# A change to a kernel

A Trainium2 kernel in Tile. Each change is traced through the code before it is run; then its result is given, and at the end why.

## The inputs

From the reference program:

~~~python
D_MODEL = 2048
BATCH = 1
SEQ = 1024
DEPTH = 1
CHUNK = 64
MIX_WIDTH = D_MODEL
ATT_WIDTH = MIX_WIDTH // 2
HG_WIDTH = MIX_WIDTH - ATT_WIDTH
ATT_HEAD_DIM = 128
ATT_HEADS = ATT_WIDTH // ATT_HEAD_DIM
ATT_LEFT_CHUNKS = 8
ATT_BAND = ATT_LEFT_CHUNKS + 1
MAX_REL = 128
HG_EXPAND = 128
HG_HEADS = HG_WIDTH // HG_EXPAND
HG_KDIM = HG_EXPAND
HG_FDIM = HG_HEADS * HG_KDIM
HG_VDIM = HG_WIDTH // HG_HEADS
IN_SPLITS = (ATT_WIDTH, ATT_WIDTH, ATT_WIDTH, ATT_WIDTH, HG_FDIM, HG_FDIM, HG_WIDTH, HG_WIDTH)
IN_COLS = sum(IN_SPLITS)
EPS = 1e-6
kernel_name = "hymba_chunkattn_hgrn2_adaln_block"
_drawn_inputs = setup_inputs
def setup_inputs(seed: int = 0) -> dict:
    key = jax.random.key(seed)
    ks = jax.random.split(key, 16)
    D = D_MODEL
    f32 = jnp.float32
    nrm = lambda k, s: jax.random.normal(k, s, f32)
    return {
        "x": nrm(ks[0], (BATCH, SEQ, D)),
        "c": nrm(ks[1], (BATCH, D)),
        "norm_g": 1.0 + 0.1 * nrm(ks[2], (DEPTH, D)),
        "w_ada": nrm(ks[3], (DEPTH, D, 3 * D)) * D ** -0.5,
        "b_ada": 0.01 * nrm(ks[4], (DEPTH, 3 * D)),
        "w_in": nrm(ks[5], (DEPTH, D, IN_COLS)) * D ** -0.5,
        "q_norm_g": 1.0 + 0.1 * nrm(ks[6], (DEPTH, ATT_HEAD_DIM)),
        "k_norm_g": 1.0 + 0.1 * nrm(ks[7], (DEPTH, ATT_HEAD_DIM)),
        "rel_bias": 0.5 * nrm(ks[8], (DEPTH, ATT_HEADS, 2 * MAX_REL + 1)),
        "lower_bounds": nrm(ks[9], (DEPTH + 1, HG_FDIM)),
        "hg_norm_g": 1.0 + 0.1 * nrm(ks[10], (DEPTH, HG_VDIM)),
        "w_out": nrm(ks[11], (DEPTH, MIX_WIDTH, D)) * MIX_WIDTH ** -0.5,
    }
def setup_inputs(seed=0):
    import zlib
    import numpy as np
    out = dict(_drawn_inputs(seed))
    spreads = {}
    factors = {'b_ada': 5.985, 'q_norm_g': 8.0, 'k_norm_g': 8.0, 'rel_bias': 3.522, 'lower_bounds': 2.916}
    for name, (base, spread) in spreads.items():
        noise = np.random.default_rng([zlib.crc32(name.encode()), seed]).standard_normal(out[name].shape)
        drawn = base * np.exp(spread * noise) if base else spread * noise
        out[name] = __import__('jax').numpy.asarray(drawn.astype(out[name].dtype))
    for name, factor in factors.items():
        out[name] = (out[name] * factor).astype(out[name].dtype)
    return out
~~~

## The kernel

This version passes the check below. Parts that the changes do not touch are left out, as marked.

~~~python
from contextlib import ExitStack
import concourse.bass as bass
import concourse.tile as tile
from concourse import mybir
from concourse._compat import with_exitstack
F32 = mybir.dt.float32
F32R = mybir.dt.float32r
BF16 = mybir.dt.bfloat16
I32 = mybir.dt.int32
U8 = mybir.dt.uint8
AF = mybir.ActivationFunctionType
OP = mybir.AluOpType
AX = mybir.AxisListType
PSUM = bass.MemoryType.PSUM
DRAM = bass.MemoryType.DRAM
T = 1024
D = 2048
NT = T // 128
NK = D // 128
HW = 1024
NH = 8
# ... lines 22 to 42 left out
def act_cost(what, out, *ins, **kw):
    n = 0.1 + free_size(out) * 0.00084
    return n + 0.1 * (hasattr(kw.get("scale"), "shape") + hasattr(kw.get("bias"), "shape") + ("accum_out" in kw))
def pool_cost(what, out, *ins, **kw):
    return 0.25 + free_size(out) * (0.166 if kw.get("op") == OP.pow else 0.0024)
# ... lines 48 to 50 left out
class Engine:
    cur = None
    def __init__(self, eng, main, cost):
        self.eng, self.main, self.cost, self.free = eng, main, cost, 0.0
    def __getattr__(self, op):
        f = getattr(self.eng, op)
        def issue(*a, **kw):
            st = Engine.cur or self.main
            start = max(self.free, st.t if st is not self.main else self.main.t)
            self.free = start + self.cost(op, *a, **kw)
            if st is not self.main:
                st.t = self.free + 0.13
            if self.cost is pe_cost:
                self.main.t = self.free
            return f(*a, **kw)
        return issue
NEG = -1.0e30
# ... lines 68 to 75 stand in the diff
@with_exitstack
def tile_hymba(ctx, tc, x, c, norm_g, w_ada, b_ada, w_in, q_norm_g, k_norm_g, rel_bias,
               lower_bounds, hg_norm_g, w_out, out):
    nc = tc.nc
    x = x.rearrange("o t d -> (o t) d")
    out = out.rearrange("o t d -> (o t) d")
    w_ada = w_ada.rearrange("o d m -> (o d) m")
    w_in = w_in.rearrange("o d m -> (o d) m")
    w_out = w_out.rearrange("o d m -> (o d) m")
    wada_v = w_ada.rearrange("(k p) m -> p k m", p=128)
    win_v = w_in.rearrange("(k p) m -> p k m", p=128)
# ... lines 87 to 89 left out
    const = ctx.enter_context(tc.tile_pool(name="const", bufs=1))
    hp = ctx.enter_context(tc.tile_pool(name="hp", bufs=32))
    wp = ctx.enter_context(tc.tile_pool(name="wp", bufs=3))
    big = ctx.enter_context(tc.tile_pool(name="big", bufs=NBIG))
    sm = ctx.enter_context(tc.tile_pool(name="sm", bufs=1))
    pj = ctx.enter_context(tc.tile_pool(name="pj", bufs=4, space=PSUM))
    mx_ctx = tc.tile_pool(name="mx", bufs=1, space=PSUM)
    mx = mx_ctx.__enter__()
    dr = ctx.enter_context(tc.tile_pool(name="dr", bufs=1, space=DRAM))
    ctx.enter_context(tc.manual_schedule())
    main = Stream()
    V, A = Engine(nc.vector, main, dve_cost), Engine(nc.scalar, main, act_cost)
    P, PE = Engine(nc.gpsimd, main, pool_cost), Engine(nc.tensor, main, pe_cost)
    DMA = nc.sync
    def T4(name, shape=(128, 1024), dt=F32):
        return big.tile(list(shape), dt, tag="t4", name=name)
# ... lines 106 to 112 left out
    V.tensor_scalar(ident, jp, 0.0, None, op0=OP.is_equal)
# ... lines 114 to 125 left out
    rel = sm.tile([8, 257], F32, tag="PT", name="rel")
# ... lines 127 to 135 left out
    for half in range(2):
        for t in range(NT):
            xh.append(hp.tile([128, 1024], F32, tag="h", name=f"x{half}_{t}"))
# ... lines 139 to 142 left out
    def ada_steps(ks):
        nd = 8 // len(ks)
# ... lines 145 to 201 left out
    hhi, hlo = [], []
    def make_h(ks, p):
# ... lines 204 to 210 left out
        for k in ks:
            hhi.append(hp.tile([128, 1024], F32R, tag="h", name=f"hh{k}"))
            hlo.append(hp.tile([128, 1024], F32R, tag="h", name=f"hl{k}"))
# ... lines 214 to 236 left out
        p = pj.tile([128, 512], F32, tag="pj", name="xTp")
# ... lines 238 to 250 left out
    for t in range(NT):
# ... lines 252 to 255 left out
        if t == 6:
# ... lines 257 to 263 left out
            A.activation(cth, cols[:, R_C:R_C + 16], AF.Tanh, scale=0.5)
            V.scalar_tensor_tensor(cth, cth, 1.0, cols[:, R_C:R_C + 16], op0=OP.add, op1=OP.mult)
            V.tensor_scalar(cth, cth, 0.5, None, op0=OP.mult)
            V.tensor_copy(cact[:, :, 0], cth)
        for k, eng in FIRSTHALF.get(t, ()):
            x_transpose(0, k, V if eng else A)
    for k, eng in FIRSTHALF[8]:
        x_transpose(0, k, V if eng else A)
    x_scale(NT - 1)
    for k, eng in FIRSTHALF[9]:
        x_transpose(0, k, V if eng else A)
# ... lines 275 to 277 left out
        ks = groups[g]
        p = pm if g else psC[:, 1, :]
        for ds in ada_steps(ks):
            ada_part(ks, p, ds)
            ada_load()
            yield
        ada_cols(ks, p)
        make_h(ks, p)
        yield
# ... lines 287 to 295 stand in the diff
                runs, i = [], 0
                while i < len(cs):
                    j = i + 1
                    while j < len(cs) and cs[j] - cs[j - 1] == cs[i + 1] - cs[i]:
                        j += 1
                    runs.append((i, j, cs[i], cs[i + 1] - cs[i] if j > i + 1 else 128))
                    i = j
                for i, j, c0, step in runs:
                    if step == 128 and ks[-1] == ks[0] + len(ks) - 1:
                        DMA.dma_start(r[:, :, i * 128:j * 128], src[:, ks[0]:ks[-1] + 1, c0:c0 + (j - i) * 128])
                        continue
                    for d, k in enumerate(ks):
                        o = r[:, d, i * 128:j * 128]
                        if step == 128:
                            DMA.dma_start(o, src[:, k, c0:c0 + (j - i) * 128])
                        else:
                            b = src[:, k, :].rearrange("p (i c) -> p i c", c=HW)
                            b = b[:, c0 // HW:(c0 + step * (j - i - 1)) // HW + 1:step // HW, c0 % HW:c0 % HW + 128]
                            DMA.dma_start(o.rearrange("p (i c) -> p i c", c=128), b)
# ... lines 315 to 321 stand in the diff
                hi = wp.tile([128, 2, 256], F32R, tag="whi", name="whi")
                lo = wp.tile([128, 2, 256], F32R, tag="wlo", name="wlo")
                A.activation(hi, raw, AF.Copy)
                V.tensor_sub(lo, raw, hi.bitcast(F32))
                self.t[self.ns] = (hi, lo)
                self.ns += 1
        def get(self, n):
            self.split(n)
            return self.t[n]
    def nat_unit(o, ahi, alo, t, w, i, k, first):
        hi, lo = w
        ts = slice(t * 128, (t + 1) * 128)
        last = k == NK - 1
        PE.matmul(o, ahi[:, ts], hi[:, i, :], start=(k == 0 and first), stop=False, skip_group_check=True)
        PE.matmul(o, ahi[:, ts], lo[:, i, :], start=False, stop=False, skip_group_check=True)
        PE.matmul(o, alo[:, ts], hi[:, i, :], start=False, stop=last, skip_group_check=True)
    def wide_unit(o, ahi, alo, t, w, k):
        hi, lo = (a.rearrange("p a b -> p (a b)") for a in w)
        ts = slice(t * 128, (t + 1) * 128)
        PE.matmul(o, ahi[:, ts], hi, start=(k == 0), stop=False)
        PE.matmul(o, ahi[:, ts], lo, start=False, stop=False)
        PE.matmul(o, alo[:, ts], hi, start=False, stop=(k == NK - 1))
    def tr_unit(o, k, h, w, i, cs):
        hi, lo = w
        ts = slice(h * 512, (h + 1) * 512)
# ... lines 347 to 360 left out
    Amat = const.tile([128, 8, 128], F32, name="Amat")
# ... lines 362 to 371 left out
        V.tensor_scalar(la, la, 0.5, None, op0=OP.mult)
# ... lines 373 to 381 left out
        V.tensor_tensor(xs, xs, xt, op=OP.bitwise_xor)
        V.tensor_copy(xf, xs)
        V.tensor_scalar(up, jp, 0.0, None, op0=OP.is_ge)
        V.scalar_tensor_tensor(masks[:, 0, :], xf, 8.0, up, op0=OP.is_lt, op1=OP.mult)
        V.scalar_tensor_tensor(masks[:, 2, :], xf, 16.0, up, op0=OP.is_ge, op1=OP.mult)
        V.scalar_tensor_tensor(up, xf, 8.0, up, op0=OP.is_ge, op1=OP.mult)
# ... lines 388 to 390 left out
    done = set()
    active = []
    def spawn(gen):
        st = Stream()
        st.t = PE.free
        active.append((gen, st))
    def run_ready():
        again = True
        while again:
            again = False
            for e in list(active):
                gen, st = e
                if st.t + MARGIN > PE.free:
                    continue
                Engine.cur = st
                r = next(gen, "end")
                Engine.cur = main
                if r == "end":
                    active.remove(e)
                elif r is not None:
                    st.t = PE.free + 0.2
                    if r not in done:
                        continue
                again = True
    def need(flag):
# ... lines 416 to 426 stand in the diff
            evac_vi(sa, sh, ps[:, 256:512], t)
    def evac_z(st, ps, i):
        if i == 0:
            st["z"] = T4("z")
# ... lines 431 to 436 stand in the diff
        def half(b):
            n = st["qk"][b]
            ss = sm.tile([128, 4, 2], F32, tag="qkss", name="qkss", bufs=2)
            for t in range(4):
                for j in range(2):
                    A.activation(junk, n[:, t, j * 128:(j + 1) * 128], AF.Square, accum_out=ss[:, t, j:j + 1])
                if t % 2:
                    yield
            r = rstd(ss.rearrange("p a b -> p (a b)"), 8, "qkr")
            yield
            if h and b == 0:
                yield from need(("att", h - 1))
            nonlocal qhi, qlo, khi, klo, nb
            if b == 0:
                nb = sm.tile([128, 256], F32, tag="nb", name="nb")
                DMA.dma_start(nb, bass.AP(tensor=rdr.tensor, offset=rdr.offset + h * 384, ap=[[1, 128], [1, 256]]))
# ... lines 453 to 456 left out
            for j in range(2):
                for t in range(4):
                    PE.transpose(p[:, (4 * j + t) * 128:(4 * j + t + 1) * 128], n[:, 2 * t + j, :], ident)
# ... lines 460 to 471 left out
        for i in range(NT):
# ... lines 473 to 475 left out
            j0 = max(0, i - 4)
            n = i - j0 + 1
            w = n * 128
            while "gb" in done:
                wait(0.3)
# ... lines 481 to 496 left out
            for o, a, e in parts:
                ks = slice(j0 * 128 + a, j0 * 128 + e)
                o = p[:, o:o + e - a]
                PE.matmul(o, qhi[:, qs], khi[:, ks], start=True, stop=False)
                PE.matmul(o, qhi[:, qs], klo[:, ks], start=False, stop=False)
                PE.matmul(o, qlo[:, qs], khi[:, ks], start=False, stop=True)
# ... lines 503 to 505 left out
            V.tensor_reduce(m[:, 0:1], S, axis=AX.XY if w == 640 else AX.X, op=OP.max, negate=True)
            A.activation(Pv, S, AF.Exp, bias=m[:, 0:1], accum_out=m[:, 1:2])
            V.reciprocal(m[:, 2:3], m[:, 1:2])
            V.tensor_scalar(Pt[:, 0:w], Pt[:, 0:w], m[:, 2:3], None, op0=OP.mult)
            yield
            for j in range(n):
                PE.transpose(p[:, j * 128:(j + 1) * 128], Pt[:, j * 128:(j + 1) * 128], ident)
            PT = sm.tile([128, 640], F32, tag="PT", name="PT")
            A.activation(PT[:, 0:w], p[:, 0:w], AF.Copy)
            yield
            if i == 6:
                yield from need(("v", h))
            if i == 0:
# ... lines 519 to 531 stand in the diff
    O = {}
    OA = {}
    def half_tile(j):
        if j % 2 == 0:
            OA["half"] = hp.tile([128, 1024], F32, tag="h", name="oah")
        return OA["half"][:, (j % 2) * 512:(j % 2) * 512 + 512]
    def out_sums(j, a11, a12, a21, a22):
        y = hp.tile([128, 1024], F32, tag="h", name="oay")
        a7 = half_tile(j)
# ... lines 541 to 548 left out
    def finish(kt, oT, direct):
        if direct:
            O[kt] = oT
            if len(O) == 2:
                a, b = O[NH - 1], O[2 * NH - 1]
                out_sums(NH - 1, a[:, 0:512], b[:, 0:512], a[:, 512:1024], b[:, 512:1024])
        else:
            DMA.dma_start(odr[slot[kt]], oT)
    def hg_evac_qf(h, st):
        st["Q"], st["K"], st["F"] = T4("hgQ"), T4("hgK"), T4("hgF")
    def hg_bank_q(st, ps, i):
        q = st["Q"][:, i * 512:(i + 1) * 512]
        A.activation(q, ps, AF.Tanh, scale=0.5)
        V.scalar_tensor_tensor(q, q, 1.0, ps, op0=OP.add, op1=OP.mult)
    def hg_bank_f(st, ps, i):
# ... lines 564 to 569 stand in the diff
        V.tensor_scalar(F, F, la[:, h:h + 1], lb[:, h:h + 1], op0=OP.mult, op1=OP.add)
        yield
        V.tensor_scalar(F, F, FMIN, None, op0=OP.max)
        yield
        Dt, Rt = T4("hgD"), T4("hgR")
        ti = sm.tile([128, 256], F32, tag="hgT", name="hgT", bufs=2)
        d8, f8, q8, k8, r8 = (a.rearrange("p (n j) -> p n j", j=8) for a in (Dt, F, Q, K, Rt))
        V.tensor_copy(d8[:, :, 2:5:2], f8[:, :, 3:5])
        V.tensor_mul(d8[:, :, 1:6:4], d8[:, :, 2:5:2], f8[:, :, 2:6:3])
# ... lines 579 to 603 left out
        def level(p, w):
            for n in range(8):
                for a in range(0, 128, w):
                    s = slice(n * 128 + a, n * 128 + a + w)
                    PE.matmul(p[a:a + w, n, a:a + w], K[:, s], Q[:, s], start=True, stop=True,
                              skip_group_check=True, tile_position=(0, a))
# ... lines 610 to 623 left out
        for l in range(3, 7):
# ... lines 625 to 628 left out
            elif l == 5:
                for n in range(8):
                    for a in (0, 64):
                        PE.matmul(p[a:a + 32, n, a + 32:a + 64], K[:, n * 128 + a:n * 128 + a + 32],
                                  Q[:, n * 128 + a + 32:n * 128 + a + 64], start=True, stop=True,
                                  skip_group_check=True, tile_position=(0, a))
                yield
            else:
                for n in range(8):
                    PE.matmul(p[0:64, n, 64:128], K[:, n * 128:n * 128 + 64],
                              Q[:, n * 128 + 64:n * 128 + 128], start=True, stop=True,
                              skip_group_check=True, tile_position=(0, 0))
# ... lines 641 to 644 left out
            for buf, mine, other in ((Q, 1, 0), (K, 0, 1)):
# ... lines 646 to 653 left out
            elif l == 6:
                take(2, p)
            yield
        dec = lev
        pk = MH("kT_")
        for n in range(7):
            PE.transpose(pk[:, n * 128:(n + 1) * 128], K[:, n * 128:(n + 1) * 128], ident)
        KN = T4("hgKN", (128, 8, 128))
        A.activation(KN.rearrange("p a b -> p (a b)")[:, :896], pk[:, :896], AF.Copy)
        yield
        yield from need(("v", NH + h))
# ... lines 665 to 682 stand in the diff
                      skip_group_check=True)
        ss = sm.tile([128, 8], F32, tag="hgss", name="hgss", bufs=2)
        junk = sm.tile([128, 128], BF16, tag="junk", name="junk", bufs=2)
        for n in range(8):
            A.activation(junk, po[:, n, :], AF.Square, accum_out=ss[:, n:n + 1])
            if n % 2:
                yield
        r = rstd(ss, 8, "hgr")
        yield
        on = T4("hgon", (128, 8, 128))
        V.tensor_mul(on, po, r.unsqueeze(2).to_broadcast([128, 8, 128]))
        yield
        pt = MH("hgoT")
        for n in range(8):
# ... lines 697 to 707 stand in the diff
        def load(n):
            g, j, d = steps[n]
            c0 = 2 * D + g * 1024 + j * 512
            DMA.dma_start(w2[:, n % 2, :], wada_v[:, d, c0:c0 + 512])
        load(0)
        load(1)
        for n, (g, j, d) in enumerate(steps):
            Engine.cur.t = max(Engine.cur.t, PE.free) + GATEPACE
            yield
            if j == d == 0:
                acc = T4("gacc")
            a, w, cc = acc[:, j * 512:(j + 1) * 512], w2[:, n % 2, :], cth[:, d:d + 1]
            if d == 0:
                V.tensor_scalar(a, w, cc, None, op0=OP.mult)
            else:
                V.scalar_tensor_tensor(a, w, cc, a, op0=OP.mult, op1=OP.add)
            if n + 2 < len(steps):
                load(n + 2)
            if j == 1 and d == 8:
                row = T4("brow", (1, 1024))
                DMA.dma_start(row, b_ada[:, 2 * D + g * 1024:2 * D + (g + 1) * 1024])
            if j == 1 and d == NK - 1:
                yield
                V.tensor_add(acc[0:1, :], acc[0:1, :], row)
                DMA.dma_start(gdr[g], acc)
        wait(10.0)
        yield
        yield from wout_gen()
    def wout_gen():
        for q in range(2):
            a, hi, lo = T4("gl"), T4("ghi", dt=F32R), T4("glo", dt=F32R)
            DMA.dma_start(a, gdr[q])
            wait(8.0)
            yield
            A.activation(hi, a, AF.Copy)
            V.tensor_sub(lo, a, hi.bitcast(F32))
            wait(5.0)
            yield
            while "ma" in done:
                wait(0.3)
                yield
            p = MA("gb")
            for s in (slice(0, 512), slice(512, 1024)):
                PE.matmul(p[:, s], onesr.to_broadcast([128, 128]), hi[:, s], start=True, stop=False)
                PE.matmul(p[:, s], onesr.to_broadcast([128, 128]), lo[:, s], start=False, stop=True)
            gate = T4("gateb")
            A.activation(gate, p, AF.Copy)
            done.add("gb")
# ... lines 756 to 765 stand in the diff
                yield
                for r in (r1, r2):
                    for i in range(2):
                        yield from idle()
                        V.tensor_mul(r[:, i, :], r[:, i, :], gate[:, i, :])
                        yield
                b11, b12, b21, b22 = r1[:, 0, :], r1[:, 1, :], r2[:, 0, :], r2[:, 1, :]
                for ma, mb, fa, fb in ((1, 3, (V.tensor_add, b11, b22), (V.tensor_sub, b12, b22)),
                                       (4, 6, (V.tensor_sub, b21, b11), (V.tensor_add, b11, b12))):
                    o = T4("wos", (128, 2, 512))
                    yield from idle()
                    fa[0](o[:, 0, :], *fa[1:])
                    yield from idle()
                    fb[0](o[:, 1, :], *fb[1:])
                    wait(2.0)
                    yield
                    DMA.dma_start(wdr[q, ma - 1, j], o[:, 0, :])
                    DMA.dma_start(wdr[q, mb - 1, j], o[:, 1, :])
                    if ma == 1:
                        DMA.dma_start(wdr[q, 1, j], b11)
                        DMA.dma_start(wdr[q, 4, j], b22)
                yield from idle()
                V.tensor_add(b21, b21, b22)
# ... lines 789 to 797 stand in the diff
    def b_(h, *blocks):
# ... lines 799 to 804 stand in the diff
    for h in range(NH):
        order += [h, NH + h]
    slot = {kt: i for i, kt in enumerate(order)}
    specs, first = [], {}
# ... lines 809 to 814 stand in the diff
            cs = b_(s[1], 4, 5) if s[0] == "qf" else b_(s[1], 3, 7)
            for k in range(0, NK, 2):
                specs.append((win_v, (k, k + 1), cs))
# ... lines 818 to 823 stand in the diff
    W.dma(1)
    W.dma(3)
    m = mod(0)
    for k in range(NK):
        if k in (2, 4, 8, 12, 13)[:4]:
            next(m)
        if k == (2, 4, 8, 12, 13)[4]:
            W.split(0)
            next(m)
        x_transpose(1, k, A if k % 2 else V)
    bank = [pj.tile([128, 512], F32, tag="pj", name="pjn") for _ in range(4)]
    bank += [psB[:, 0, :], psB[:, 1, :], psC[:, 0, :], psC[:, 1, 0:256]]
    rrev = sm.tile([8, 384], F32, tag="P", name="rrev")
    V.memset(rrev, 0.0)
    V.tensor_scalar(rrev[:, 0:256], rel[:, 1:257], rel[:, 256:257], None, op0=OP.subtract)
# ... lines 839 to 846 stand in the diff
        units = [(k, t) for k in ks for t in ((7, 4, 5, 6, 0, 1, 2, 3) if m else (7, 6, 5, 4, 0, 1, 2, 3))]
        for u, (k, t) in enumerate(units):
            if u in at:
                next(m)
            w = W.get(k)
            if t < 7:
                wide_unit(bank[t], hhi[k], hlo[k], t, w, k)
            else:
                nat_unit(bank[7], hhi[k], hlo[k], 7, w, 0, k, True)
            if t == 5 and k < NK - 1:
                W.split(k + 1)
                W.dma(k + 4)
            if t == 1 and k == NK - 2:
                W.split(k + 2)
                W.dma(k + 5)
            if k == NK - 1:
                for t_ in {6: (7, 6), 4: (5, 4)}.get(t, (t,) if t < 4 else ()):
                    evac_all(st, st_hg[0], bank[t_], t_)
    done.add(("qk", 0))
    spawn(att_mix(0, st, False))
    spawn(tables())
# ... lines 868 to 882 left out
    def right_dma(n):
        for i in range(len(raws), min(n + 1, len(steps))):
            q, m, j = steps[i]
            raws[i] = wp.tile([128, 512], F32, tag="wraw", name="wraw", bufs=4)
            DMA.dma_start(raws[i], wdr[q, m - 1, j])
    def right_split(n):
        right_dma(n)
        for i in range(len(wsp), min(n + 1, len(steps))):
            hi = wp.tile([128, 512], F32R, tag="whi", name="whi")
            lo = wp.tile([128, 512], F32R, tag="wlo", name="wlo")
            A.activation(hi, raws[i], AF.Copy)
            V.tensor_sub(lo, raws[i], hi.bitcast(F32))
            wsp[i] = (hi, lo)
    def left_split(n):
        for i in range(len(asp), min(n + 1, len(steps))):
            _, m, j = steps[i]
            while j not in OA:
                PE.free += 0.5
                run_ready()
            hl = T4("ahl", (128, 2, 512), F32R)
            A.activation(hl[:, 0, :], OA[j][m], AF.Copy)
            V.tensor_sub(hl[:, 1, :], OA[j][m], hl[:, 0, :].bitcast(F32))
            asp[i] = hl
    later, stores = None, []
# ... lines 907 to 916 stand in the diff
                n = first[sl] + k
# ... lines 918 to 923 stand in the diff
                    if k == NK - 1:
                        evac_all(sa, sh, ps[u], 4 * half + u)
                    run_ready()
            if half == 0:
                spawn(att_mix(h, sa, h == NH - 1))
            else:
                done.update((("qk", h), ("v", h), ("v", NH + h)))
        else:
            if sl == slices[0]:
                rest = MH("rest", (128, 256))
            for kk in range(8):
                n = first[sl] + kk * (2 if sl == slices[0] else 1)
                w = W.get(n)
                last = kk == 7
                if last:
                    done.add("edge")
                for u in range(4):
                    ahead(n, u)
                    if sl == slices[-1] and u == (kk < 7) and kk >= 1:
                        reload_o(kk - 1)
                        if kk >= 6:
# ... lines 945 to 950 stand in the diff
                        run_ready()
                    if last:
                        if kind == "qf":
                            if u == 0:
                                hg_evac_qf(h, sh)
                            (hg_bank_q if b == 0 else hg_bank_f)(sh, ps[u], hf)
                        else:
                            evac_z((sa, sh)[b], ps[u], hf)
                        run_ready()
                if sl == slices[0]:
                    w = W.get(n + 1)
                    ahead(n + 1, 0)
                    for k in (2 * kk, 2 * kk + 1):
                        nat_unit(rest, hhi[k], hlo[k], 7, w, k % 2, k, True)
                        run_ready()
# ... lines 966 to 973 stand in the diff
                done.add(("z", h))
        run_ready()
    xs = {}
    def load_x(i, q, r, c, u):
        t, c0 = 4 * (r - 1) + u, q * 1024 + (c - 1) * 512
        xs[i] = T4("xs", (128, 512))
        DMA.dma_start(xs[i], x_v[:, t, c0:c0 + 512])
    def store(q, r, c, u, y):
        t, c0 = 4 * (r - 1) + u, q * 1024 + (c - 1) * 512
        DMA.dma_start(out_v[:, t, c0:c0 + 512], y)
    def finals(q, C):
        todo = [("22", u) for u in range(4)] + [(k_, u) for u in range(4) for k_ in ("v+", "v-", "21", "12", "11")]
        need_x = [e for e in todo if e[0] in BLOCK]
        late = []
# ... lines 988 to 990 left out
        for k_, u in todo:
            yield
            v = C["v"][u]
            if k_ == "v+":
                V.tensor_add(v, v, C["21"][u])
            elif k_ == "v-":
# ... lines 997 to 1013 left out
    banks = [[pj.tile([128, 512], F32, tag="pj", name="pjo") for _ in range(4)], None]
    n = 0
    sums = (None for j in range(NH) for _ in more_sums(j))
    for q in range(2):
        C = {}
        for m, s_, fresh in CHAIN:
            if s_ == 1 and banks[1] is None:
                mx_ctx.__exit__(None, None, None)
                po_ = ctx.enter_context(tc.tile_pool(name="po", bufs=4, space=PSUM))
                banks[1] = [po_.tile([128, 512], F32, tag="po", name="po") for _ in range(4)]
            for j in range(NH):
                for u in range(4):
# ... lines 1026 to 1034 left out
                    ts = slice(u * 128, (u + 1) * 128)
                    first, last = fresh and j == 0, j == NH - 1
# ... lines 1037 to 1042 left out
                    if last:
# ... lines 1044 to 1049 left out
                        elif m in (4, 5):
                            k_ = {4: "21", 5: "12"}[m]
# ... lines 1052 to 1082 left out
def kernel(**inputs):
# ... lines 1084 to 1090 left out
    for name in _INS:
        a = _np.ascontiguousarray(inputs[name])
        arrays[f"in_{name}_dram"] = a
        args.append(nc.dram_tensor(f"in_{name}_dram", a.shape, _mybir.dt.from_np(a.dtype), kind="ExternalInput").ap())
    for i, (shape, dtype) in enumerate(_OUTS):
        dt = _mybir.dt.from_np(_np.dtype(dtype))
        args.append(nc.dram_tensor(f"out_{i}_dram", shape, dt, kind="ExternalOutput").ap())
# ... lines 1098 to 1101 left out
~~~

## The check

Each version is built for the chip and then run in the instruction-level simulator with its race detector on. The run must end, and the outputs must be finite and agree with the reference within bounds. A version can fail by a data race, a semaphore race, a deadlock, NaN or inf, wrong values, a read of memory that it has not written, or a refusal by the build. The simulator fills memory that was never written with NaN and refuses most reads of bytes that still belong to an earlier tile. Tile gives a tile its slot at its first write; tiles of one tag take their slots in the order in which the code first writes them, while other ready work may be reordered; a deadlock over slots is found when the kernel is built.

## Change 1, to the kernel above

~~~diff
--- before.py
+++ after.py
@@ -68,8 +68,9 @@
 FMIN = 1.0e-9
 NBIG = 14
 POOLED = (2, 3, 6, 7)
-GATEPACE = 5.0
-OUTPACE = 20.0
+GATEPACE = 2.5
+OUTPACE = 4.0
+SUMHEADS = range(2, 7)
 FIRSTHALF = {4: ((0, 1), (1, 1)), 5: ((2, 1), (3, 1)), 6: ((4, 1),), 7: tuple((k, 0) for k in range(5, 10)),
              8: ((10, 0), (11, 0)), 9: ((12, 1), (13, 0), (14, 1), (15, 0))}
 MODAT = {(2, 2): (1, 3, 5, 9, 12), (2, 1): (5, 9, 12), (1, 1): (1, 2, 4), (1, 2): (1, 2, 3, 4, 6)}
@@ -287,9 +288,9 @@
     gates = []
     class Weights:
         def __init__(self, specs):
-            self.specs, self.raw, self.t, self.nd, self.ns = specs, {}, {}, 0, 0
+            self.specs, self.raw, self.t, self.nd, self.ns, self.end = specs, {}, {}, 0, 0, len(specs)
         def dma(self, n):
-            while self.nd < min(n + 1, len(self.specs)):
+            while self.nd < min(n + 1, self.end):
                 src, ks, cs = self.specs[self.nd]
                 raw = wp.tile([128, 2, 256], F32, tag="wraw", name="wraw", bufs=4)
                 r = raw.rearrange("p a b -> p (a b)").rearrange("p (k c) -> p k c", k=len(ks))
@@ -315,7 +316,7 @@
                 self.raw[self.nd] = raw
                 self.nd += 1
         def split(self, n):
-            n = min(n, len(self.specs) - 1)
+            n = min(n, self.end - 1)
             self.dma(n)
             while self.ns <= n:
                 raw = self.raw.pop(self.ns)
@@ -416,11 +417,13 @@
         while flag not in done:
             yield flag
     def evac_vi(sa, sh, ps, t):
-        A.activation(sa["v"][:, t, :], ps[:, 0:128], AF.Copy)
-        A.activation(sh["v"][:, t, :], ps[:, 128:256], AF.Copy)
+        A.activation(sa["v"][t], ps[:, 0:128], AF.Copy)
+        A.activation(sh["v"][t], ps[:, 128:256], AF.Copy)
     def evac_all(sa, sh, ps, t):
         if "v" not in sa:
-            sa["v"], sh["v"] = T4("v", (128, 8, 128)), T4("v", (128, 8, 128))
+            for s_ in (sa, sh):
+                v = T4("v", (128, 8, 128))
+                s_["v"] = [v[:, i, :] for i in range(8)]
             sa["qk"] = [T4("qk", (128, 4, 256)) for _ in range(2)]
         V.tensor_copy(sa["qk"][t // 4][:, t % 4, :], ps[:, 0:256])
         if ps.shape[-1] == 512:
@@ -431,6 +434,14 @@
         z = st["z"][:, i * 512:(i + 1) * 512]
         A.activation(z, ps, AF.Tanh, scale=0.5)
         V.scalar_tensor_tensor(z, z, 1.0, ps, op0=OP.add, op1=OP.mult)
+    def silu2(st, name):
+        if st.get("sums"):
+            a = st[name]
+            b = T4("sig")
+            A.activation(b, a, AF.Tanh, scale=0.5)
+            yield
+            V.scalar_tensor_tensor(a, b, 1.0, a, op0=OP.add, op1=OP.mult)
+            yield
     def att_mix(h, st, direct):
         junk = sm.tile([128, 128], BF16, tag="junk", name="junk", bufs=2)
         qhi = qlo = khi = klo = nb = None
@@ -519,13 +530,14 @@
                 oT = T4("oT")
             o = p[:, 640:768]
             for j in range(n):
-                PE.matmul(o, st["v"][:, j0 + j, :], PT[:, j * 128:(j + 1) * 128], start=(j == 0),
+                PE.matmul(o, st["v"][j0 + j], PT[:, j * 128:(j + 1) * 128], start=(j == 0),
                           stop=(j == n - 1))
             A.activation(oT[:, qs], o, AF.Copy)
             done.discard("ma")
             yield
         done.add(("att", h))
         yield from need(("z", h))
+        yield from silu2(st, "z")
         V.scalar_tensor_tensor(oT, oT, 0.5, st["z"], op0=OP.mult, op1=OP.mult)
         finish(h, oT, direct)
         yield
@@ -564,6 +576,10 @@
         A.activation(st["F"][:, i * 512:(i + 1) * 512], ps, AF.Tanh, scale=0.5)
     def hg_mix(h, st, direct):
         yield from need("tables")
+        if st.get("sums"):
+            st["K"] = T4("hgK")
+            A.activation(st["F"], st["F"], AF.Tanh, scale=0.5)
+            yield from silu2(st, "Q")
         Q, K, F = st["Q"], st["K"], st["F"]
         V.tensor_scalar(K, F, lh[:, h:h + 1], lh[:, 8 + h:9 + h], op0=OP.mult, op1=OP.add)
         yield
@@ -665,18 +681,17 @@
         v = st["v"]
         pu = MH("hgU", (128, 8, 128))
         for n in range(7):
-            PE.matmul(pu[:, n, :], KN[:, n, :], v[:, n, :], start=True, stop=True)
+            PE.matmul(pu[:, n, :], KN[:, n, :], v[n], start=True, stop=True)
         yield
         S = T4("hgS", (128, 8, 128))
         V.tensor_copy(S[:, 1, :], pu[:, 0, :])
         for n in range(1, 7):
-            yield
             V.scalar_tensor_tensor(S[:, n + 1, :], S[:, n, :], dec[:, n:n + 1], pu[:, n, :],
                                    op0=OP.mult, op1=OP.add)
         yield
         po = MH("hgo", (128, 8, 128))
         for n in range(8):
-            PE.matmul(po[:, n, :], Amat[:, n, :], v[:, n, :], start=(n % 4 == 0), stop=(n == 0),
+            PE.matmul(po[:, n, :], Amat[:, n, :], v[n], start=(n % 4 == 0), stop=(n == 0),
                       skip_group_check=True)
         for n in range(1, 8):
             PE.matmul(po[:, n, :], Q[:, n * 128:(n + 1) * 128], S[:, n, :], start=False, stop=True,
@@ -697,11 +712,45 @@
             PE.transpose(pt[:, n * 128:(n + 1) * 128], on[:, n, :], ident)
         yield
         yield from need(("z", h))
+        yield from silu2(st, "z")
         oT = T4("oT")
         V.scalar_tensor_tensor(oT, pt, gcol[:, 2:3], st["z"], op0=OP.mult, op1=OP.mult)
         finish(NH + h, oT, direct)
         done.add(("hg", h))
         yield
+    def left_gen():
+        last = None
+        def low():
+            o, m, k = last
+            V.tensor_sub(o[:, 1, :], o[:, 1, :].bitcast(F32), o[:, 0, :].bitcast(F32))
+            DMA.dma_start(ldr[SLOT[m], k], o.bitcast(F32))
+            done.add(("left", m, k))
+        t0, t1 = slice(0, 512), slice(512, 1024)
+        for k in range(8):
+            for k_ in (k, k + 8):
+                DMA.dma_start(hdr[k_][:, 0, :], hhi[k_].bitcast(F32))
+                DMA.dma_start(hdr[k_][:, 1, :], hlo[k_].bitcast(F32))
+            for m in (2, 5, 1, 7, 6):
+                op, (ka, ta), (kb, tb) = {
+                    1: (V.tensor_add, (k, t0), (k + 8, t1)), 2: (V.tensor_add, (k, t1), (k + 8, t1)),
+                    5: (V.tensor_add, (k, t0), (k + 8, t0)), 6: (V.tensor_sub, (k, t1), (k, t0)),
+                    7: (V.tensor_sub, (k + 8, t0), (k + 8, t1))}[m]
+                yield from idle(1.0)
+                if last:
+                    low()
+                o = T4("ls", (128, 2, 512), F32R)
+                hi, lo = o[:, 0, :].bitcast(F32), o[:, 1, :].bitcast(F32)
+                op(hi, hhi[ka][:, ta].bitcast(F32), hhi[kb][:, tb].bitcast(F32))
+                op(lo, hlo[ka][:, ta].bitcast(F32), hlo[kb][:, tb].bitcast(F32))
+                yield from idle(1.0)
+                V.tensor_add(lo, lo, hi)
+                A.activation(o[:, 0, :], lo, AF.Copy)
+                last = (o, m, k)
+                wait(0.3)
+                yield
+        low()
+        yield from gate_gen()
+    SLOT = {2: 0, 5: 1, 1: 2, 7: 3, 6: 4}
     def gate_gen():
         w2 = T4("wadag", (128, 2, 512))
         steps = [(g, j, d) for g in range(2) for j in range(2) for d in range(NK)]
@@ -756,10 +805,16 @@
             wait(1.5)
             yield
             done.discard("gb")
-            gate = gate.rearrange("p (a b) -> p a b", a=2)
+            DMA.dma_start(gbdr[q], gate)
             yield
             for j in range(NH):
+                while "tight" in done and ("att", SUMHEADS[-1]) not in done:
+                    wait(1.0)
+                    yield
                 r1, r2 = T4("wor", (128, 2, 512)), T4("wor", (128, 2, 512))
+                gate = T4("gateb")
+                DMA.dma_start(gate, gbdr[q])
+                gate = gate.rearrange("p (a b) -> p a b", a=2)
                 for r, e in ((r1, 2 * j), (r2, 2 * j + 1)):
                     DMA.dma_start(r.rearrange("p a b -> p (a b)"), wout_v[:, order[e], q * 1024:(q + 1) * 1024])
                 wait(OUTPACE)
@@ -789,9 +844,9 @@
                 wait(2.0)
                 yield
                 DMA.dma_start(wdr[q, 6, j], b21)
-    def idle():
-        while V.free > PE.free - 0.3 or "edge" in done:
-            wait(0.3)
+    def idle(slack=0.3):
+        while V.free > PE.free + slack or "edge" in done:
+            wait(0.25)
             yield
     def wait(us):
         Engine.cur.t = max(Engine.cur.t, PE.free) + us
@@ -799,6 +854,9 @@
         return [i * HW + h * 128 for i in blocks]
     slices = []
     for h in range(NH):
+        if h in SUMHEADS:
+            slices.append(("sums", h, 0))
+            continue
         al = [("all", h, 0), ("all", h, 1)] if h else []
         slices += al + [("qf", h, 0), ("zz", h, 0)] if h < NH - 1 else [("qf", h, 0)] + al + [("zz", h, 0)]
     order = []
@@ -809,6 +867,8 @@
     specs += [(win_v, (k,), b_(0, 0, 1, 2, 6)) for k in range(NK)]
     for s in slices:
         first[s] = len(specs)
+        if s[0] == "sums":
+            continue
         if s[0] == "all":
             specs += [(win_v, (k,), b_(s[1], 0, 1, 2, 6)) for k in range(NK)]
         else:
@@ -818,6 +878,7 @@
                 if s == slices[0]:
                     specs.append((win_v, (k, k + 1), b_(0, 2, 6)))
     W = Weights(specs)
+    W.end = first[("sums", SUMHEADS[0], 0)]
     st_att = [dict() for _ in range(NH)]
     st_hg = [dict() for _ in range(NH)]
     st = st_att[0]
@@ -839,8 +900,11 @@
     rdr = dr.tile([8, 384], F32, name="rdr")
     DMA.dma_start(rdr, rrev)
     gdr = dr.tile([2, 128, 1024], F32, name="gdr")
+    gbdr = dr.tile([2, 128, 1024], F32, name="gbdr")
     odr = dr.tile([14, 128, 1024], F32, name="odr")
     wdr = dr.tile([2, 7, NH, 128, 512], F32, name="wdr")
+    hdr = dr.tile([NK, 128, 2, 1024], F32, name="hdr")
+    ldr = dr.tile([5, NH, 128, 2, 512], F32, name="ldr")
     for g, ks in enumerate(groups):
         m = mod(g + 1) if g + 1 < len(groups) else None
         at = MODAT[len(ks), len(groups[g + 1])] if m else ()
@@ -907,10 +971,167 @@
     def res(name):
         t = [hp.tile([128, 2, 512], F32, tag="h", name=name) if i < 1 else T4(name, (128, 2, 512)) for i in range(2)]
         return [t[u // 2][:, u % 2, :] for u in range(4)]
+    HCHAIN = ((2, True), (4, False), (3, True), (5, False), (1, True), (7, False), (6, True))
+    LEFT3 = {3: (0, slice(0, 512)), 4: (8, slice(512, 1024))}
+    COLS = ((0, 1, 4, 5), (2, 6, 3, 7))
+    hsteps = [(h, m, k) for h in SUMHEADS for m, _ in HCHAIN for k in range(8)]
+    hleft, hraw, hres, hsp = {}, {}, {}, {}
+    nload = [0]
+    def w_block(o, h, k, c):
+        for i in range(2):
+            a, e = COLS[c][2 * i:2 * i + 2]
+            b = win_v[:, k, :].rearrange("p (i c) -> p i c", c=HW)[:, a:e + 1:e - a, h * 128:h * 128 + 128]
+            DMA.dma_start(o[:, 256 * i:256 * i + 256].rearrange("p (i c) -> p i c", c=128), b)
+    def h_dma(n):
+        while nload[0] < min(n + 1, len(hsteps)):
+            i = nload[0]
+            h, m, k = hsteps[i]
+            if m == 2:
+                r = hres[h, k] = hp.tile([128, 2, 512], F32, tag="h", name="wres")
+                w_block(r[:, 0, :], h, k, 0)
+            lt = hleft[i] = hp.tile([128, 2, 512], F32R, tag="h", name="left")
+            if m in LEFT3:
+                k0, ts = LEFT3[m]
+                DMA.dma_start(lt.bitcast(F32), hdr[k0 + k][:, :, ts])
+            else:
+                while ("left", m, k) not in done:
+                    PE.free += 0.5
+                    run_ready()
+                DMA.dma_start(lt.bitcast(F32), ldr[SLOT[m], k])
+            if m == 2:
+                w_block(r[:, 1, :], h, k + 8, 1)
+            if m in (3, 4, 6, 7):
+                w = hraw[i] = wp.tile([128, 512], F32, tag="wraw", name="wraw", bufs=4)
+                if m in (3, 6):
+                    w_block(w, h, k, 1)
+                else:
+                    w_block(w, h, k + 8, 0)
+            nload[0] += 1
+    def h_split(n):
+        h_dma(n)
+        for i in range(len(hsp), min(n + 1, len(hsteps))):
+            h, m, k = hsteps[i]
+            b11, b22 = hres[h, k][:, 0, :], hres[h, k][:, 1, :]
+            if m == 2:
+                w = b11
+            elif m == 5:
+                w = b22
+            elif m == 1:
+                w = wp.tile([128, 512], F32, tag="wraw", name="wraw", bufs=4)
+                V.tensor_add(w, b11, b22)
+            else:
+                w = hraw.pop(i)
+                op, b = {3: (V.tensor_sub, b22), 4: (V.tensor_sub, b11), 6: (V.tensor_add, b11),
+                         7: (V.tensor_add, b22)}[m]
+                op(w, w, b)
+            hi = wp.tile([128, 512], F32R, tag="whi", name="whi")
+            lo = wp.tile([128, 512], F32R, tag="wlo", name="wlo")
+            A.activation(hi, w, AF.Copy)
+            V.tensor_sub(lo, w, hi.bitcast(F32))
+            hsp[i] = (hi, lo)
+    reload = [0]
+    def reload_h(n):
+        while reload[0] < min(n, NK):
+            k = reload[0]
+            for i, l in enumerate((hhi, hlo)):
+                l[k] = hp.tile([128, 1024], F32R, tag="h", name=("hh", "hl")[i])
+                DMA.dma_start(l[k].bitcast(F32), hdr[k][:, i, :])
+            reload[0] += 1
+    def sums_head(h, sa, sh):
+        T = lambda name, late=False: (T4(name, (128, 4, 256)) if late and h == SUMHEADS[-1] else
+                                      hp.tile([128, 4, 256], F32, tag="h", name=name))
+        flat = lambda t: t.rearrange("p a b -> p (a b)")
+        C = {}
+        def make(qk=None, vi=None):
+            if qk is not None:
+                sa.setdefault("qk", [None, None])[qk] = T("qk")
+                if qk == 0:
+                    sh["Q"], sh["F"] = flat(T("hgQ", True)), flat(T("hgF"))
+                n, (a, b), o = sa["qk"][qk], (sh["Q"], sh["F"]), ("11", "21")[qk]
+            else:
+                t = T("vi", True)
+                if vi == 0:
+                    sa["v"], sh["v"] = [], []
+                    sa["z"], sh["z"] = flat(T("z", True)), flat(T("z", True))
+                sa["v"] += [t[:, i, 0:128] for i in range(4)]
+                sh["v"] += [t[:, i, 128:256] for i in range(4)]
+                n, (a, b), o = t, (sa["z"], sh["z"]), ("12", "22")[vi]
+            r = slice(512 * (qk or vi or 0), 512 * (qk or vi or 0) + 512)
+            C[o] = [flat(n)[:, 0:512], flat(n)[:, 512:1024], a[:, r], b[:, r]]
+        sa["sums"] = sh["sums"] = True
+        base = (h - SUMHEADS[0]) * 56
+        todo = []
+        for i, (m, fresh) in enumerate(HCHAIN):
+            if h == SUMHEADS[-1] and m == 3:
+                done.add("tight")
+            if fresh:
+                b = [pj.tile([128, 512], F32, tag="pj", name="pj") for _ in range(4)]
+            for k in range(8):
+                n = base + i * 8 + k
+                if k == 7:
+                    done.add("edge")
+                for u in range(4):
+                    if u == 0:
+                        h_dma(n + 4)
+                        h_split(n + 2)
+                    (whi, wlo), lt = hsp[n], hleft[n]
+                    start, stop = fresh and k == 0, k == 7
+                    if u < 2:
+                        for t in range(2):
+                            o = b[u][:, 256 * t:256 * t + 256]
+                            ts = slice(256 * u + 128 * t, 256 * u + 128 * t + 128)
+                            PE.matmul(o, lt[:, 0, ts], whi[:, 0:256], start=start and t == 0, stop=False, skip_group_check=True)
+                            PE.matmul(o, lt[:, 0, ts], wlo[:, 0:256], start=False, stop=False, skip_group_check=True)
+                            PE.matmul(o, lt[:, 1, ts], whi[:, 0:256], start=False, stop=stop, skip_group_check=True)
+                    else:
+                        cs = slice(128 * u, 128 * u + 128)
+                        PE.matmul(b[u], whi[:, cs], lt[:, 0, :], start=start, stop=False, skip_group_check=True)
+                        PE.matmul(b[u], wlo[:, cs], lt[:, 0, :], start=False, stop=False, skip_group_check=True)
+                        PE.matmul(b[u], whi[:, cs], lt[:, 1, :], start=False, stop=stop, skip_group_check=True)
+                    if k == 7:
+                        if m == 2:
+                            if u == 0:
+                                make(qk=0)
+                            A.activation(C["11"][u], b[u], AF.Copy, scale=-1.0)
+                        elif m == 4:
+                            if u == 0:
+                                make(qk=1)
+                            A.activation(C["21"][u], b[u], AF.Copy)
+                        elif m in (3, 7):
+                            V.tensor_add(C["11"][u], C["11"][u], b[u])
+                        elif m == 5:
+                            if u == 0:
+                                make(vi=0)
+                            A.activation(C["12"][u], b[u], AF.Copy)
+                        elif m == 1:
+                            if u == 0:
+                                make(vi=1)
+                            V.tensor_add(C["22"][u], C["11"][u], b[u])
+                            todo += [(V.tensor_add, u, "21"), (V.tensor_sub, u, "12")]
+                        else:
+                            V.tensor_add(C["22"][u], C["22"][u], b[u])
+                    elif todo and u % 2:
+                        op, u_, o = todo.pop(0)
+                        op(C["11"][u_], C["11"][u_], C[o][u_])
+                    run_ready()
+                if h == SUMHEADS[-1] and i >= 6:
+                    reload_h(k // 2)
+            done.discard("edge")
+            if m == 7:
+                spawn(att_mix(h, sa, False))
+                spawn(hg_mix(h, sh, False))
+        done.update((("qk", h), ("v", h), ("v", NH + h), ("z", h)))
     for sl in slices:
         kind, h, half = sl
         done.discard("edge")
         sa, sh = st_att[h], st_hg[h]
+        if kind == "sums":
+            sums_head(h, sa, sh)
+            run_ready()
+            if h == SUMHEADS[-1]:
+                W.end = len(specs)
+                W.dma(first[slices[slices.index(sl) + 1]] + 2)
+            continue
         ps = [pj.tile([128, 512], F32, tag="pj", name="pj") for _ in range(4)]
         if kind == "all":
             for k in range(NK):
@@ -918,6 +1139,8 @@
                 w = W.get(n)
                 if k >= NK - 2:
                     done.add("edge")
+                if reload[0]:
+                    reload_h(k + 8)
                 for u in range(4):
                     ahead(n, u)
                     wide_unit(ps[u], hhi[k], hlo[k], 4 * half + u, w, k)
@@ -945,6 +1168,12 @@
                             right_dma(2 * kk - 10)
                             right_split(kk - 6)
                             left_split(kk - 6)
+                    if kind == "zz" and h + 1 in SUMHEADS and u == 0 and kk >= 5:
+                        h_dma(kk - 5)
+                        if kk == 7:
+                            h_split(0)
+                    if reload[0]:
+                        reload_h(2 * kk + 8)
                     b, hf = u // 2, u % 2
                     for i in range(2):
                         tr_unit(ps[u], 2 * kk + i, hf, w, i, slice(b * 128, (b + 1) * 128))
@@ -966,8 +1195,8 @@
                     if last:
                         evac_vi(sa, sh, rest, 7)
                         done.update((("v", 0), ("v", NH)))
-            if sl == ("zz", 0, 0):
-                spawn(gate_gen())
+            if sl == ("qf", 0, 0):
+                spawn(left_gen())
             if kind == "qf":
                 spawn(hg_mix(h, sh, h == NH - 1))
             else:
~~~

### Trace

1. The hunks, in order.
- Constants: pacing values; `SUMHEADS` covers heads 2..6.
- `Weights.end` stops the prefetch into `wraw`, `whi`, `wlo`.
- `evac_vi`, `evac_all`, `att_mix`, `hg_mix`: `v` becomes a list of 8 views.
- `silu2`: new `T4("sig")`, tag `t4`.
- `hg_mix`: allocates `K` for sums heads; one `yield` removed.
- `left_gen`: stores `hhi`/`hlo` to `hdr`, five sums per k to `ldr`, tiles `ls`.
- `wout_gen`: `gate` goes through `gbdr`; "tight" wait.
- `idle`, `slices`, `specs`: pacing; "sums" slices.
- DRAM tiles `gbdr`, `hdr`, `ldr`.
- `w_block`, `h_dma`, `h_split`, `reload_h`, `sums_head`: tags `h` (32 slots), `wraw` (4), `whi`/`wlo` (3), `pj` (4 banks).
- Main loop: `reload_h` and `h_dma` calls; `left_gen` spawned after ("qf",0,0).

2. Is the seven-product algebra right? A11 = (k, t0), A12 = (k+8, t0), A21 = (k, t1), A22 = (k+8, t1). B11 = `w_block(h,k,0)`, B22 = `w_block(h,k+8,1)`, B12 = (k,1), B21 = (k+8,0). Left m=2 is A21+A22, m=5 A11+A12, m=1 A11+A22, m=6 A21−A11, m=7 A12−A22; `LEFT3` gives A11 and A22. The rights are B11, B21−B11, B12−B22, B22, B11+B22, B21+B22, B12+B11, which match M2, M4, M3, M5, M1, M7, M6.
- `C["11"]` = −M2, then +M3. `C["21"]` = M2+M4, since m=4 is not fresh. `C["12"]` = M3+M5.
- `C["22"]` = M3−M2+M1, then +M6, which is C22.
- The `todo` adds C21 and subtracts C12: (M3−M2)+(M2+M4)−(M3+M5) = M4−M5. At m=7 the bank holds M1+M7, giving C11.
- The eight `todo` entries pop at u=1,3 for k=0..3 of m=7, after the `C["22"]` reads and before k=7.

3. Layouts. `a:e+1:e-a` gives blocks (0,1),(4,5) and (2,6),(3,7). For u<2 the output holds tokens 256u+128t by 256 columns, which is `flat(n)` rows 2u+t of `[128,4,256]`. For u=2,3 `whi[:, 256:384]` is block 4 (Q) or 3 (attention z), and `384:512` is block 5 (F) or 7. `make(qk=1)` takes 512:1024, and `make(vi=0)` takes 0:512. These agree with `evac_all`, `hg_bank_q` and `evac_z`; `silu2` supplies the deferred tanh, and `F` gets its tanh after m=7.

4. PSUM bits. The Trainium skill page "PSUM — Partial Sum Buffer" states that a first matmul clears the bits of the whole bank and that later matmuls overwrite where bits are clear. `start=start and t == 0` fires once per bank; t=1 overwrites columns 256:512. Reading at k=7 of m=2, after `stop=True`, and continuing with m=4 reads a partial sum, which Tile orders per bank.

5. DRAM writers. `hdr[k]` and `hdr[k+8]` are stored at the top of trip k; `("left",2,k)` is set later, and all eight m=2 steps precede the first `hdr` read at m=4. `ldr` reads sit behind `while ("left", m, k) not in done`. `gbdr[q]` is stored before the j loop. All readers are traced after their writers.

6. Operands. `V.tensor_add(C, C, b[u])` has one PSUM input. `low()` writes `o[:, 1, :]` as F32R from VectorE, the same form as `V.tensor_sub(lo, raw, hi.bitcast(F32))`. The loads use `lt.bitcast(F32)` and read from F32 DRAM tiles, so `nc.sync` casts nothing. Whether the build accepts an F32R matmul operand written by DMA through an F32 view, the Trainium skill does not say; this remains a refusal risk.

7. Slots of tag `h` at entry to head 2. `hhi` and `hlo` hold 16+16 = 32 of 32 slots, and `reload_h` confirms that the change plans for their release. In ("zz",1,0), `tr_unit(ps[u], 2*kk+i, ...)` last reads k=2kk, 2kk+1 in trip kk. At kk=5, u=0, trips 0..4 have released 20 tiles, provided `left_gen` has read them. `h_dma(0)` needs only `("left",2,0)`, so later `left_gen` trips can be traced afterwards, each holding `hhi[k]`, `hhi[k+8]`. A new `h` tile can then wait only while no slot is free. Steps 0..4 need 10 tiles. If `left_gen` has finished trip k−1, indices 0..k−1 and 8..k+7 are free, 4k tiles, against 2(k+1) for steps 0..k; for k≥1 that fits. The first `wres` of step 0 is traced before its spin, but `left_gen` runs through ("zz",0), two "all" slices, "qf" and "zz" of head 1, so trip 0 is long past.

8. Peak of `h` inside heads 2..5. Live: 8 `wres`, up to 5 `left` (n..n+4), and 8 result tiles (qk×2, Q, F, vi×2, z×2): 21. The previous head's 8 results add up to 29. `wres` is last read at m=6 in `h_split`, one per k, while the next head's arrive from k=4, adding about 2. `half_tile` and `out_sums` also take `h`, but `finish(..., False)` stores to `odr`. The worst case is near 31 of 32.

9. Head 6. `late` sends Q, vi×2, z×2 to `t4`; qk×2 and F stay in `h`. `reload_h(k // 2)` at m=6 reaches 3, so 6 tiles, while `wres` drains. The next slice is ("qf",7,0). At kk=0 `reload_h(8)` makes 16 tiles; kk=4 makes all 32. This requires qk×2 and F of head 6 to be released. Is their last reader traced before those DMAs under `tc.manual_schedule()`? `att_mix` and `hg_mix` for head 6 are spawned after m=7, so they have the whole m=6 chain (8 trips) plus four "qf" trips of about 5 µs of matmul each. `qk` is consumed in `half(0)` and `half(1)`, the first behind `need(("att", 5))`; head 5's attention was spawned a full head earlier, 56 steps. F is read in the early products of `hg_mix`, before the first `level`; its last reader is in lines 579 to 603, left out. The printed lines show room, not a cycle.

10. Tags `wraw`, `whi`. At step n, `h_dma(n+4)` then `h_split(n+2)`: raws n+2..n+4 are live, plus the m=1 sum tile when step n+2 is m=1, at most 4; m=1 steps have no `hraw`. Splits n, n+1, n+2 fill the 3 slots, n−1 having been read by matmuls already traced. In ("zz",1) at kk=7, `W.end` leaves only spec 7 current, so `h_split(0)` fits. After head 6, `W.dma(first+2)` takes 3 free raws.

11. Tag `t4`, 14 slots. New holders are `ls` (2), a per-j `gateb`, `sig`, and five late tiles in head 6, where "tight" holds `wout_gen` back until `("att", 6)`. A j trip already begun completes on VectorE. The full count depends on the left-out mix bodies and cannot be formed.

12. The removed `yield` in the `S` loop carries no wait; Tile keeps the read-after-write chain. `Amat` is shared between heads, and Tile orders accesses as traced; within heads 2..6, head h+1's `hg_mix` starts 56 steps after head h's.

13. Accuracy. The left sums add hi and lo in fp32 and split again; the right sums are fp32 before the split. The error grows by a small factor at fp32 level.

14. No certain fault appears. The possible ones, ranked: a slot deadlock in `h` or `t4` around head 6, then a build refusal of the DMA-written F32R operand. The riskiest new access is `reload_h` filling all 32 `h` slots; `late and h == SUMHEADS[-1]` with the early `spawn` after m=7 closes it. The forecast is a pass.

Verdict before the run: it passes the check (chance of passing: 60 in 100).

### Result

The version passed the check.

## Why change 1 passed

A near version deadlocked:

~~~text
DeadlockException: Deadlock detected!
Tile hl_15456 (needed by I-15457, InstDMACopy from kernel.py::1034) is waiting for a slot of tag 'h' of pool 'hp' (bufs=32); all of that tag's slots are held by hgQ_13380, hh_14500, hh_14624, hh_14746, hh_14884, hh_15030, hh_15160, hh_15164, hh_15168, hh_15222, hh_15226, hh_15284, hh_15288, hh_15395, hh_15399, hh_15450, hh_15454, hl_14502, hl_14626, hl_14748, hl_14886, hl_15032, hl_15162, hl_15166, hl_15170, hl_15224, hl_15228, hl_15286, hl_15290, hl_15397, hl_15401, hl_15452.
If the tiles on a line above must be live at the same time, raise bufs= for their tag or give some of them another tag.
  line 1323, in kernel: with _tile.TileContext(nc) as tc:
~~~

From that version to this one:

~~~diff
--- before.py
+++ after.py
@@ -806,5 +806,5 @@
             yield
             done.discard("gb")
-            gate = gate.rearrange("p (a b) -> p a b", a=2)
+            DMA.dma_start(gbdr[q], gate)
             yield
             for j in range(NH):
@@ -813,4 +813,7 @@
                     yield
                 r1, r2 = T4("wor", (128, 2, 512)), T4("wor", (128, 2, 512))
+                gate = T4("gateb")
+                DMA.dma_start(gate, gbdr[q])
+                gate = gate.rearrange("p (a b) -> p a b", a=2)
                 for r, e in ((r1, 2 * j), (r2, 2 * j + 1)):
                     DMA.dma_start(r.rearrange("p a b -> p (a b)"), wout_v[:, order[e], q * 1024:(q + 1) * 1024])
@@ -898,4 +901,5 @@
     DMA.dma_start(rdr, rrev)
     gdr = dr.tile([2, 128, 1024], F32, name="gdr")
+    gbdr = dr.tile([2, 128, 1024], F32, name="gbdr")
     odr = dr.tile([14, 128, 1024], F32, name="odr")
     wdr = dr.tile([2, 7, NH, 128, 512], F32, name="wdr")
@@ -1043,5 +1047,5 @@
                 sa.setdefault("qk", [None, None])[qk] = T("qk")
                 if qk == 0:
-                    sh["Q"], sh["F"] = flat(T("hgQ")), flat(T("hgF"))
+                    sh["Q"], sh["F"] = flat(T("hgQ", True)), flat(T("hgF"))
                 n, (a, b), o = sa["qk"][qk], (sh["Q"], sh["F"]), ("11", "21")[qk]
             else:
@@ -1111,6 +1115,6 @@
                         op(C["11"][u_], C["11"][u_], C[o][u_])
                     run_ready()
-                if h == SUMHEADS[-1] and i >= 4:
-                    reload_h(((i - 4) * 8 + k) // 4)
+                if h == SUMHEADS[-1] and i >= 6:
+                    reload_h(k // 2)
             done.discard("edge")
             if m == 7:
~~~

The tightest place is tag `h` of pool `hp` (`bufs=32`). `reload_h` allocates an `hh` and an `hl` tile for each of 16 k, 32 tiles, so every slot is needed once `reload_h(2 * kk + 8)` reaches 16 at kk=4 of ("qf",7,0). The rule comes from the code (the count) and the message: no other `h` tile may be live then.

The near version allocated `flat(T("hgQ"))`, leaving head 6's Q in `h`. The message lists 16 `hh`, 15 `hl` and `hgQ_13380`: 32 slots, with `hl_15456` waiting as the last reload. `Q` is read late in `hg_mix`, in `PE.matmul(po[:, n, :], Q[...], S[:, n, :], ...)`. Under `tc.manual_schedule()` that reader likely stood behind the projection matmuls that need the last `hl`; the message does not name it.

`T("hgQ", True)` closes this: with `late and h == SUMHEADS[-1]`, head 6's Q goes to `t4`. No `qk` or `hgF` tile is among the holders, so those were released in time even there.

The later start of `reload_h` (`i >= 6`) lowers the count during head 6 from 10 reloaded tiles to 6, but the final need stays 32. The `gbdr` hunk takes `gateb` out of `t4` while `wout_gen` waits on "tight", which frees a slot of the tag that Q now uses. Which hunk is needed alone was not run. Heads 2 to 5 keep Q in `h` safely, likely because their `hg_mix` is spawned a full head or more before the reload starts, so the last reader of Q is traced before it.

The trace in hindsight. The forecast was right. Steps 9 and 14 decided it: they counted all 32 `h` slots at kk=4 of ("qf",7,0) and named `late and h == SUMHEADS[-1]` as the closing line; the near deadlock confirms that for Q.

Step 10 is false in "leaves only spec 7 current": that split is `first[sl] + 7`, spec 87 (16+16+8+16+16+8+8 = 88 = `W.end`).

Step 9's release of F rested on left-out lines, and its timing, like step 7's "long past", was a guess. Step 8 is false in "adding about 2": when the next head's first `wres` arrives at k=4 of m=6, `h_split` has already traced the last read of the old `wres` 0 to 5, so old and new together never exceed 8 and its sum is 29, not 31. Step 11 formed no count. The result settles the `h` and `t4` counts for this build, and shows that the build accepts the DMA-written F32R operand of step 6; chip behaviour was not run.

To carry over. When a change lends the slots of a fully used tag to temporary tiles and later reloads the original set, count the slots at the last reload. Find the last reader of each borrowed tile and check that it is not queued behind work that needs the reload.
